# Encoder layer: latent and dilated attention, output projection, gated embedding, final norm

A Trainium2 kernel in Tile, and a series of changes to it. Each change is traced through the code, then its result is given.

The kernel emits a long list of `steps`, which load weight tiles by DMA, split them into a high and a low `F32R` half, and run three matmuls per product into PSUM banks. The activations are turned by TensorE and split in the same way into `xT` and `x1T`, and several weight blocks replace plain products by seven sums-and-products `M1` to `M7`. Attention, gating, norms and residual work are Python generators that `advance()` resumes at least once per step, mostly on ScalarE and VectorE. Every SBUF slot of pool `sp` and every PSUM bank has one buffer per tag, weights rotate over three `hi`/`lo` and four `raw` buffers, and Python `flags` decide when work is emitted. Tile adds the semaphores, and a tile takes its slot only after the earlier tile in that slot has had its last access.

## The inputs

The reference program's inputs, by name, type and shape:

~~~text
x: float32 [1, 256, 4096]
p: float32 [1, 1, 256, 256]
positions: int32 [1, 256]
g_mix: float32 [1, 4096]
w_in: float32 [1, 4096, 11840]
g_q_latent: float32 [1, 1024]
w_uq: float32 [1, 1024, 3072]
g_kv_latent: float32 [1, 512]
w_ukv: float32 [1, 512, 4096]
g_out_mla: float32 [1, 2048]
g_out_dil: float32 [1, 2048]
w_out: float32 [1, 4096, 4096]
w_ple: float32 [1, 256, 4096]
g_ple: float32 [1, 4096]
w_ple_gate: float32 [1, 4096, 4096]
g_final: float32 [4096]
~~~

## The kernel

This version passes the check below. Parts that the changes do not touch are left out, as marked.

~~~python
import math
from contextlib import ExitStack
import numpy as np
import concourse.bass as bass
import concourse.tile as tile
from concourse import mybir
from concourse.masks import make_identity
from concourse._compat import with_exitstack
F32 = mybir.dt.float32
F32R = mybir.dt.float32r
I32 = mybir.dt.int32
AF = mybir.ActivationFunctionType
ALU = mybir.AluOpType
AX = mybir.AxisListType
P = 128
S = 256
NT = S // P
DM = 4096
HEADS = 16
Q_LORA, KV_LORA, NOPE, ROPE, HD = 1024, 512, 128, 64, 128
WIDTH = HEADS * HD
PLE = 256
EPS = 1e-6
THETA = 10000.0
PATTERNS = ((128, 1), (512, 4), (2048, 16))
OFF_GA = Q_LORA + KV_LORA + ROPE
OFF_Q, OFF_K, OFF_V, OFF_GB = (OFF_GA + i * WIDTH for i in range(1, 5))
SLOPES = [2.0 ** (-8.0 * (h + 1) / HEADS) for h in range(HEADS)]
FAR = 1e32
WARM = 7, 3
# ... lines 31 to 58 left out
def encoder_layer(ctx: ExitStack, tc: tile.TileContext, x, p, positions, g_mix, w_in, g_q_latent, w_uq,
# ... lines 60 to 64 left out
    cp = ctx.enter_context(tc.tile_pool(name="cp", bufs=1))
    wp = ctx.enter_context(tc.tile_pool(name="wp", bufs=3))
    sp = ctx.enter_context(tc.tile_pool(name="sp", bufs=1))
    pp = ctx.enter_context(tc.tile_pool(name="pp", bufs=1, space=bass.MemoryType.PSUM))
    ctx.enter_context(tc.manual_schedule())
    names = {}
    def slot(tag, shape, dtype=F32):
        names[tag] = names.get(tag, 0) + 1
        return sp.tile([P, *shape], dtype, tag=tag, name=f"{tag}_{names[tag]}")
    def bank(tag, shape, bufs=1):
        names[tag] = names.get(tag, 0) + 1
        return pp.tile([P, *shape], F32, tag=tag, name=f"{tag}_{names[tag]}", bufs=bufs)
# ... lines 77 to 89 left out
    def split_rows(hi, lo, src, scale):
        n = src.shape[1]
        for k in range(n):
            nc.scalar.activation(hi[:, k], src[:, k], AF.Copy, scale=scale[:, k:k + 1])
        for k in range(n):
            nc.vector.scalar_tensor_tensor(lo[:, k], src[:, k], scale[:, k:k + 1], plain(hi[:, k]), op0=ALU.mult,
                                           op1=ALU.subtract)
    def mm(ps, a, b, start, stop):
        (ah, al), (bh, bl) = a, b
        nc.tensor.matmul(ps, ah, bh, start=start, stop=False)
        nc.tensor.matmul(ps, ah, bl, start=False, stop=False)
        nc.tensor.matmul(ps, al, bh, start=False, stop=stop)
    ident = cp.tile([P, P], F32, name="ident")
    gains = slot("T6", [2, P])
    nc.gpsimd.dma_start(gains[:32, 0, :], g_mix[0].rearrange("(k p) -> k p", p=P))
    make_identity(nc, ident)
    st = cp.tile([P, 128], F32, name="st")
    taken = [0]
    def stat(n):
        lo = taken[0]
        taken[0] += n
        assert taken[0] <= 128
        return st[:, lo:lo + n]
    rows = [("q", g_q_latent, 8), ("kv", g_kv_latent, 4), ("oa", g_out_mla, 16), ("ob", g_out_dil, 16),
            ("ple", g_ple, 32)]
    n_rows = sum(n for *_, n in rows)
    gT = cp.tile([P, 32 + n_rows], F32, name="gT")
    G, at = {"mix": gT[:, :32]}, 0
    for key, g, n in rows:
        nc.gpsimd.dma_start(gains[at:at + n, 1, :], g[0].rearrange("(k p) -> k p", p=P))
        G[key] = gT[:, 32 + at:32 + at + n]
        at += n
    pos_i = cp.tile([P, NT], I32, name="pos_i")
    nc.gpsimd.dma_start(pos_i, positions[0].rearrange("(t p) -> p t", p=P))
    inv = cp.tile([P, ROPE // 2], F32, name="inv")
    nc.gpsimd.dma_start(inv, c_inv)
    ones = cp.tile([P, 1], F32, name="ones")
    nc.gpsimd.memset(ones, 1.0)
    def turn_gains(i, at, n):
        tp = turn_bank([2 * S])
        nc.tensor.transpose(tp[:, :n], gains[:n, i], ident[:n, :n])
        yield
        nc.scalar.activation(gT[:, at:at + n], tp[:, :n], AF.Copy)
    cc = cp.tile([P, NT, ROPE], F32, name="cc")
    ss = cp.tile([P, NT, ROPE], F32, name="ss")
    def rotary_tables():
# ... lines 136 to 138 left out
        posf = stat(NT)
        nc.vector.tensor_copy(posf, pos_i)
        for t in range(NT):
            nc.vector.tensor_scalar(ang[:, t], inv, posf[:, t:t + 1], None, op0=ALU.mult)
        yield
        magic = 1.5 * 2 ** 23
# ... lines 145 to 172 left out
    rs_a, rs_b = stat(2 * NT), stat(2 * NT)
    def rsqrt_mean(dst, total, n):
        w = dst.shape[1]
        a, t = rs_a[:, :w], rs_b[:, :w]
        nc.vector.tensor_scalar(a, total, 1.0 / n, EPS, op0=ALU.mult, op1=ALU.add)
        bits = dst.bitcast(I32)
        nc.vector.tensor_scalar(bits, a.bitcast(I32), 1, None, op0=ALU.logical_shift_right)
        nc.vector.tensor_scalar(bits, bits, -1.0, float(0x5F3759DF), op0=ALU.mult, op1=ALU.add)
        for _ in range(3):
            yield
            nc.vector.scalar_tensor_tensor(t, dst, -0.5, dst, op0=ALU.mult, op1=ALU.mult)
            nc.vector.tensor_tensor(t, t, a, op=ALU.mult)
            nc.vector.scalar_tensor_tensor(dst, t, 1.5, dst, op0=ALU.add, op1=ALU.mult)
    flags, urgent, waiting, running = set(), [], [], []
    ticks = [0, -9]
    def spawn(task):
        urgent.append(task)
    def advance():
        ticks[0] += 1
        if waiting and len(running) < 5 and ticks[0] - ticks[1] >= waiting[0][2] and waiting[0][0] <= flags:
            running.append(waiting.pop(0)[1])
            ticks[1] = ticks[0]
        for pool in (urgent, running):
            for task in list(pool):
                if next(task, "end") == "end":
                    pool.remove(task)
    xT = [[slot(f"A{half}{i}", [8, S], F32R) for half in "hl"] for i in range(4)]
    xs, sq = {}, stat(NT * 8).rearrange("p (t c) -> p t c", t=NT)
    junk = cp.tile([P, 512], F32, name="junk")
    acc = cp.tile([P, S], F32, name="acc")
# ... lines 203 to 210 left out
    def x_turn(b, tps):
        for k in range(2):
            for t in range(NT):
                c = (2 * (b % 2) + k) * P
                nc.tensor.transpose(tps[k][:, t * P:(t + 1) * P], xs[b // 2][:, t, c:c + P], ident)
    def x_square(b):
        i, o = divmod(b, 2)
        if o:
            nc.scalar.activation(xjunk[:, 0], xs[i][:, o], AF.Square, accum_out=sq[:, o, i:i + 1])
        else:
            nc.vector.scalar_tensor_tensor(xjunk[:, 1], xs[i][:, o], 1.0, xs[i][:, o], op0=ALU.mult, op1=ALU.mult,
                                           accum_out=sq[:, o, i:i + 1])
    def x_bank(b):
        tp = turn_bank([2, S])
        x_turn(b, (tp[:, 0], tp[:, 1]))
        kts = slice(2 * b, 2 * b + 2)
        at = slice(2 * b % 8, 2 * b % 8 + 2)
        split_rows(*(q[:, at] for q in xT[b // 4]), tp, G["mix"][:, kts])
# ... lines 229 to 325 left out
    E = {}
    def attend(h, q_src, k_src, pe, v, y, dil):
# ... lines 328 to 333 left out
        split(qk[:, 0], qk[:, 1], tp.rearrange("p a b -> p (a b)"))
        if dil:
            flags.add(("read", h))
        yield
        s = bank("s", [NT, S])
        for t in range(NT):
            a = tuple(qk[:, i, t * P:(t + 1) * P] for i in range(2))
            b = tuple(qk[:, i, S:] for i in range(2))
            mm(s[:, t], a, b, True, pe is None)
            if pe is not None:
                both = pe[0]()[:, t * P:(t + 1) * P]
                nc.tensor.matmul(s[:, t], both, pe[1][0], start=False, stop=False)
                nc.tensor.matmul(s[:, t], both, pe[1][1], start=False, stop=True)
        yield
        i = h % 2
        e = E["t"][:, i]
        nmax, l, rl = E["s"][:, i, 0], E["s"][:, i, 1], E["s"][:, i, 2]
        if not dil:
            nc.vector.tensor_reduce(nmax, s, axis=AX.X, op=ALU.max, negate=True)
            for t in range(NT):
                nc.scalar.activation(e[:, t], s[:, t], AF.Exp, bias=nmax[:, t:t + 1], accum_out=l[:, t:t + 1])
        else:
            flat = "p a b -> p (a b)"
# ... lines 357 to 367 left out
        yield
        if not dil:
            nc.vector.reciprocal(rl, l)
        for t in range(NT):
            if dil:
                nc.scalar.activation(e[:, t], e[:, t], AF.Copy, scale=rl[:, t:t + 1])
            else:
# ... lines 375 to 428 left out
    def done_uk(i):
        def task(ps):
            if i == 0:
                E["t"] = slot("T4", [2, NT, S])
                E["s"] = stat(2 * 3 * NT).rearrange("p (i a t) -> p i a t", i=2, a=3)
                for j in range(2):
                    ya[j] = slot(f"B{2 + j}", [8, S])
            pr = pairs[i]
            k = pr["kq"][:, :512].rearrange("p (t h d) -> p t h d", t=NT, h=2)
            v = slot(f"B{i % 2}", [2, NT, 2, HD], F32R)
            kv = [q.rearrange("p (h a d) -> p h a d", h=2, a=2) for q in ps]
            for t in range(NT):
                nc.scalar.activation(v[:, 0, t], kv[t][:, :, 1], AF.Copy, scale=rkv[:, t:t + 1])
                nc.vector.tensor_scalar(k[:, t], kv[t][:, :, 0], rkv[:, t:t + 1], None, op0=ALU.mult)
            for t in range(NT):
                nc.vector.scalar_tensor_tensor(v[:, 1, t], kv[t][:, :, 1], rkv[:, t:t + 1], plain(v[:, 0, t]),
                                               op0=ALU.mult, op1=ALU.subtract)
            for hh in range(2):
                h = 2 * i + hh
                waiting.append(({("uq", i)}, attend(
                    h,
                    lambda t, hh=hh: pr["q"][:, t, hh, :NOPE],
                    lambda t, hh=hh: k[:, t, hh],
                    (lambda hh=hh: pr["pe"][:, hh], tuple(T7["pe"][:, j] for j in range(2))),
                    lambda kt, hh=hh: tuple(v[:, j, kt, hh] for j in range(2)),
                    y_rows(ya, h), False), 2))
            yield
        return task
    def lhs_c(key):
        return lambda kt: (cT[key][0][:, kt], cT[key][1][:, kt])
    us, yT = {}, {}
    ry = {0: stat(NT), 1: stat(NT)}
    def y_stats(dil):
        while not all(("head", dil, h) in flags for h in range(HEADS)):
            yield
        yield
        tp = turn_bank([2 * S])
        for t in range(NT):
            nc.tensor.matmul(tp[:, t:t + 1], acc[:, t * P:(t + 1) * P], ones, start=True, stop=True)
        yield
        yield from rsqrt_mean(ry[dil], tp[:, :NT], WIDTH)
        nc.vector.tensor_tensor(ry[dil], ry[dil], rxh, op=ALU.mult)
        flags.add(("ry", dil))
    U_TAGS = ("B7a", "B7b", "B4", "T6"), ("T7", "B7a", "B7b", "T4")
    def gating(dil, c, u):
        def task():
            while ("ry", dil) not in flags or (c and ("turned", dil, c - 1) not in flags):
                yield
            yield
            for t in range(NT):
                nc.scalar.activation(u[:, t], u[:, t], AF.Copy, scale=ry[dil][:, t:t + 1])
            yield
            for b in range(2):
# ... lines 482 to 486 left out
                if b:
                    flags.add(("turned", dil, c))
                yield
                for k in range(2):
                    h = 4 * c + 2 * b + k
                    g = G["ob" if dil else "oa"][:, h:h + 1]
                    y = yb_rows(h) if dil else by_token(y_rows(ya, h))
                    nc.vector.scalar_tensor_tensor(by_token(w[:, k]) if dil else y, y, g, by_token(tp[:, k]),
                                                   op0=ALU.mult, op1=ALU.mult)
            if not dil:
                flags.add(("gated", c))
                return
            while (("yT", 0, 3) if c == 0 else ("yT", 1, 1)) not in flags and c != 1:
                yield
            if c == 2:
# ... lines 502 to 510 left out
        return task()
    def done_gate(dil, c):
        def task(ps):
            u = slot(U_TAGS[dil][c], [NT, 512])
            for t in range(NT):
                nc.scalar.activation(u[:, t], ps[t], AF.Tanh, scale=rxh[:, t:t + 1])
                nc.vector.scalar_tensor_tensor(u[:, t], u[:, t], 1.0, ps[t], op0=ALU.add, op1=ALU.mult)
                yield
            yield from gating(dil, c, u)
        return task
    QUARTERS = (0, 0, "M2"), (1, 1, "X"), (0, 1, "M3"), (1, 0, "M4")
    def gates_mid(blk):
        def task():
            u = blk.u = [slot(U_TAGS[0][h], [NT, 512]) for h in range(2)]
            ps = blk.ps
            c11, c12, c21, c22 = u[0][:, 0], u[1][:, 0], u[0][:, 1], u[1][:, 1]
            nc.scalar.activation(c11, ps["M1"], AF.Copy)
            for d, a, m in ((c22, c11, "M6"), (c12, c22, "M5"), (c21, c22, "M7"), (c22, c21, "M5")):
                nc.vector.tensor_tensor(d, a, ps[m], op=ALU.add)
            yield
        return task
    def gates_done(blk):
        def task():
            for t, h, m in QUARTERS:
                nc.vector.tensor_tensor(blk.u[h][:, t], blk.u[h][:, t], blk.ps[m], op=ALU.add)
            w = slot("T4", [2, 512])
            for old, new in ((), QUARTERS[:2]), (QUARTERS[:2], QUARTERS[2:]), (QUARTERS[2:], ()):
                yield
                for i, (t, h, m) in enumerate(old):
                    q = blk.u[h][:, t]
                    nc.vector.scalar_tensor_tensor(q, w[:, i], 1.0, q, op0=ALU.add, op1=ALU.mult)
                for i, (t, h, m) in enumerate(new):
                    nc.scalar.activation(w[:, i], blk.u[h][:, t], AF.Tanh, scale=rxh[:, t:t + 1])
            for h in range(2):
                spawn(gating(0, h, blk.u[h]))
        return task
# ... lines 547 to 557 left out
    D = {}
    D_TAGS = {("q", 0): ("B5",), ("k", 0): ("B7a", "B7b"), ("v", 0): ("B0",),
              ("q", 1): ("B6",), ("k", 1): ("B4",), ("v", 1): ("B1",)}
    def d_cols(key, h):
        return D[key, h // 8][h // 4 % 2][:, :, h % 4 * HD:(h % 4 + 1) * HD]
    def yb_rows(h):
        return d_cols("q", h)
    def d_mid(key, blk):
        def task():
            tags = D_TAGS[key]
# ... lines 568 to 579 left out
        return task
    def d_done(key, blk):
        def task():
            d = D[key]
            all_way(blk.ps, [(rxq if key[0] == "q" else rx)[:, t:t + 1] for t in range(NT)], lambda h, t: d[h][:, t])
            if key == ("v", 1):
                E["t"] = slot("T4", [2, NT, S])
                for h in range(HEADS):
                    waiting.append((set(), attend(
                        h, lambda t, h=h: d_cols("q", h)[:, t], lambda t, h=h: d_cols("k", h)[:, t], None,
                        d_cols("v", h), yb_rows(h), True), 2 + h % 2))
                spawn(y_stats(1))
                spawn(split_ya())
            yield
        return task
# ... lines 595 to 600 left out
    def need_y(j):
        return [("yT", kt // 16, (kt // 4) % 4) for kt in (2 * j, 2 * j + 1)]
    def load_res(c):
        x1[c] = slot("B7b" if c == 6 else f"T{c}", [NT, 512])
        nc.gpsimd.dma_start(x1[c], x[:, 512 * c:512 * (c + 1)].rearrange("(t p) k -> p t k", p=P))
    def x1_piece(c):
        k = c // 2
        if k not in x1T:
            x1T[k] = [slot(f"A{half}{3 - k}", [8, S], F32R) for half in "hl"]
        return [q[:, 4 * (c % 2):4 * (c % 2) + 4] for q in x1T[k]]
    def x1_turn(c):
# ... lines 612 to 614 left out
            for k in range(2):
                for t in range(NT):
                    col = (2 * b + k) * P
                    nc.tensor.transpose(tp[:, k, t * P:(t + 1) * P], x1[c][:, t, col:col + P], ident)
            yield
            kts = slice(4 * c + 2 * b, 4 * c + 2 * b + 2)
            split_rows(hi[:, 2 * b:2 * b + 2], lo[:, 2 * b:2 * b + 2], tp, G["ple"][:, kts])
        flags.add(("x1T", c))
        if c == 7:
            tot = stat(NT)
            nc.vector.tensor_reduce(tot, ss1, axis=AX.X, op=ALU.add)
            yield from rsqrt_mean(r1h, tot, DM)
            nc.vector.tensor_scalar(r1h, r1h, 0.5, None, op0=ALU.mult)
            flags.add("r1")
    def done_o(c):
        def task(ps):
            for t in range(NT):
                nc.vector.tensor_tensor(x1[c][:, t], ps[t], x1[c][:, t], op=ALU.add)
                nc.scalar.activation(junk, x1[c][:, t], AF.Square, accum_out=ss1[:, t, c:c + 1])
            yield
            yield from x1_turn(c)
        return task
    WP = ["wp"] * 3
    class Step:
        def __init__(self, load, split, run, needs=(), frees=0):
            self.load, self.split, self.run, self.needs, self.frees, self.after = load, split, run, needs, frees, None
            self.ring, self.flag, self.shape, self.phase = WP, None, [2, Q], None
        def halves(self):
            pass
    Q = 512
    class Block:
        NAMES = "M2", "X", "M3", "M4", "M1", "M5", "M6", "M7"
        def __init__(self, w, lhs, sums, name, order, needs, tags, tmp, ring, q=Q):
            self.q = q
            self.w, self.lhs, self.sums, self.name, self.needs, self.tmp = w, lhs, sums, name, needs, tmp
            self.ring, self.tags = ring, dict(zip(self.NAMES, tags))
            self.ps, self.left = {}, {}
            for kind, _ in order[0]:
                for m in ("M1", "M5", "M7", "M6", "M4", "M2", "M3") if kind == "fast" else ("M2", "X", "M3", "M4"):
                    self.left[m] = self.left.get(m, 0) + 1
        def product(self, m, a, b):
            first = m not in self.ps
            if first:
                self.ps[m] = bank(self.tags[m], [self.q])
            self.left[m] -= 1
            mm(self.ps[m], a, b, first, self.left[m] == 0)
        def load(self, kt):
            r = wp.tile([P, 2, self.q], F32, tag="raw", name=f"raw_{kt}", bufs=RAW)
# ... lines 663 to 673 left out
        def fast_steps(self, j):
# ... lines 675 to 677 left out
            S = lambda n: (lambda: self.sums[j][n])
# ... lines 679 to 732 left out
        def add(h, t, m, old):
            nc.vector.scalar_tensor_tensor(d(h, t), ps[m], sc[t], old, op0=ALU.mult, op1=ALU.add)
# ... lines 735 to 745 left out
    WIDE_O, FAST_O = 3, 6
# ... lines 747 to 759 left out
    def out_mid(k, blk):
        def task():
            ps, u = blk.ps, slot("Q0", [Q])
            x11, x21, x12, x22 = (x1[2 * k + h][:, t] for h in range(2) for t in range(NT))
            def add(d, a, b):
                nc.vector.tensor_tensor(d, a, b, op=ALU.add)
            nc.scalar.activation(u, ps["M1"], AF.Copy)
            add(x11, x11, ps["M1"])
            add(u, u, ps["M6"])
            add(x12, x12, ps["M5"])
            add(x12, x12, u)
            yield
            add(u, u, ps["M7"])
            add(x22, x22, ps["M5"])
            add(x21, x21, u)
            add(x22, x22, u)
            yield
        return task
    def out_done(k, blk):
        def task():
            quarters = ((0, 0, "M2"), (1, 1, "X"), (0, 1, "M3"), (1, 0, "M4"))
            for t, h, m in quarters:
                xc = x1[2 * k + h][:, t]
                nc.vector.tensor_tensor(xc, xc, blk.ps[m], op=ALU.add)
            yield
            turns_ = [x1_turn(2 * k + h) for h in range(2)]
            for h in range(2):
                for t in range(NT):
                    c = 2 * k + h
                    nc.scalar.activation(junk, x1[c][:, t], AF.Square, accum_out=ss1[:, t, c:c + 1])
                yield from turns_[h]
        return task
    pT, ple, gF, U = [], {}, [], []
    part2 = [stat(1) for _ in range(NT)]
    FAST, WIDE = 7, 4
# ... lines 795 to 816 left out
    def load_g():
        while "z used" not in flags:
            yield
        for i in range(2):
            gF.append(slot(f"B{2 + i}", [2048]))
        for c in (1, 4, 0, 2, 3, 5, 6, 7):
            nc.sync.dma_start(g_cols(512 * c), g_final[512 * c:512 * (c + 1)].unsqueeze(0).to_broadcast([P, 512]))
            yield
        while ("mid", WIDE - 1) not in flags:
            yield
        for c in EARLY:
            yield
            for t in range(NT):
                nc.vector.tensor_tensor(x1[c][:, t], x1[c][:, t], g_cols(512 * c), op=ALU.mult)
    P4 = {}
    EARLY = 1, 4
    WIDE_PLE = {(0, 0): "m2", (0, 1): "m3", (1, 0): "t0", (1, 1): "t1"}
    def wide_ple(k, q):
        ps = {}
        def step(kt):
            box = []
            def load():
                box.append(wp.tile([P, 2, q], F32, tag="raw", name=f"raw_e{kt}", bufs=RAW))
# ... lines 840 to 858 left out
    def wide_mid(k, blk):
        def task():
            e = blk.e = slot("B1", [4, blk.q])
            ps = blk.ps
            nc.scalar.activation(e[:, 0], ps["M1"], AF.Copy)
            for d, a, b in ((3, 0, "M6"), (1, 3, "M5"), (2, 3, "M7"), (3, 2, "M5")):
                nc.vector.tensor_tensor(e[:, d], e[:, a], ps[b], op=ALU.add)
            flags.add(("mid", k))
            yield
        return task
    def wide_done(k, blk):
        def pieces(h, i):
            lo, out = 1024 * k + blk.q * h, []
            while lo < 1024 * k + blk.q * (h + 1):
                n = min(512 - lo % 512, 1024 * k + blk.q * (h + 1) - lo)
                at = lo - 1024 * k - blk.q * h
                out.append((blk.e[:, i, at:at + n], x1[lo // 512], slice(lo % 512, lo % 512 + n), 2 * k + h + len(out)))
                lo += n
            return out
        def task():
            e, ps = blk.e, blk.ps
            quarters = ((0, 0, 0, "M2"), (3, 1, 1, "X"), (1, 0, 1, "M3"), (2, 1, 0, "M4"))
            if k == WIDE - 1:
                yield
            for i, t, h, m in quarters:
                nc.vector.tensor_tensor(e[:, i], e[:, i], ps[m], op=ALU.add)
            yield
            for n in range(6):
                for i, t, h, m in quarters[n:n + 1]:
                    nc.scalar.activation(e[:, i], e[:, i], AF.Tanh, scale=r1h[:, t:t + 1])
                for i, t, h, m in quarters[n - 1:n] if n else ():
                    nc.vector.scalar_tensor_tensor(e[:, i], e[:, i], 1.0, P4[t, h][:, :blk.q], op0=ALU.add, op1=ALU.mult)
                    for u, xc, at, _ in pieces(h, i):
                        nc.vector.tensor_tensor(xc[:, t, at], u, xc[:, t, at], op=ALU.add)
                for i, t, h, m in quarters[n - 2:n - 1] if n > 1 else ():
                    for u, xc, at, c in pieces(h, i):
                        nc.scalar.activation(u, xc[:, t, at], AF.Square, accum_out=ss2[:, t, c:c + 1])
                yield
            if k == WIDE - 1:
                for t in range(NT):
                    nc.vector.tensor_reduce(part2[t], ss2[:, t, :9], axis=AX.X, op=ALU.add)
                    nc.vector.tensor_scalar(part2[t], part2[t], 1.0 / DM, EPS, op0=ALU.mult, op1=ALU.add)
                flags.add("part2")
        return task
    def load_p():
        ptok = slot("Q0", [NT, PLE])
        nc.gpsimd.dma_start(ptok, p.rearrange("(t p) c -> p t c", p=P))
        pt = pT[0]
        yield
# ... lines 908 to 917 left out
    def done_p(c):
        def task(ps):
            ple[c] = ps
            yield
        return task
    def g_cols(lo):
        return gF[lo // 2048][:, lo % 2048:lo % 2048 + 512]
    def done_last(t, ps):
        def task():
            assert "part2" in flags
            if not U:
                U.extend([slot("Q0", [512]), junk])
            u, xc = U[t][:, :256], x1[7][:, t, 256:]
            nc.scalar.activation(u, ps[t], AF.Tanh, scale=r1h[:, t:t + 1])
            nc.vector.scalar_tensor_tensor(u, u, 1.0, ple[8][t], op0=ALU.add, op1=ALU.mult)
            nc.vector.tensor_tensor(xc, u, xc, op=ALU.add)
            nc.vector.scalar_tensor_tensor(u, xc, 1.0, xc, op0=ALU.mult, op1=ALU.mult, accum_out=ss2[:, t, 9:10])
            yield from finish(t)
        return task
# ... lines 937 to 957 left out
    M = ("m0", "m1"), ("m2", "m3")
# ... lines 959 to 963 left out
    def add(ch, lo=0, hi=None):
        steps.extend((ch, j) for j in range(lo, ch.nk // ch.per if hi is None else hi))
    def cols(w, lo, n):
        return w[:, lo:lo + n]
    def from_x(lo, n, done):
        return Chunk(cols(w_in, lo, n), 32, n, lhs_x, banks(), done)
# ... lines 970 to 972 left out
    EVEN = "m0", "m1", "s", "o", "m2", "m3", "t0", "t1"
    LAST = "m2", "m3", "s", "o", "m0", "m1", "t0", "t1"
    def weave(fast, lead, trail, e=0):
        n = len(fast)
        inner, out, given = 32 - 2 * n - lead - trail, "c" * lead, 0
        for i in range(n):
            k = inner * (i + 1) // n - given
            given += k
            out += "c" * (k - 1) + "s" + "c" * (k > 0) + "sss"
        out += "c" * trail
        if e:
            out = out[:len(out) - trail + e] + "ee" + out[len(out) - trail + e:]
        rest = [kt for kt in range(32) if kt // 2 not in fast]
        return [("fast", j) for j in fast] + [("plain", kt) for kt in rest], out
    def lay(blk, order, mid, done, ple=None, after=(), used={}):
        pairs, shape = order
        step = {"s": iter([x for kind, j in pairs if kind == "fast" for x in blk.fast_steps(j)]),
                "c": iter([x for kind, kt in pairs if kind == "plain" for x in blk.plain_step(kt)]), "e": iter(ple or ())}
        last = shape.rindex("s")
        for i, key in enumerate(shape):
            x = next(step[key])
            x.shape = [2, blk.q]
            x.ring = WP + list(after) if after != () and i > last else blk.ring
            if key == "s":
                x.flag = used.get(shape[:i + 1].count("s") / 4)
            if i == last:
                x.after = mid
            if i == len(shape) - 1:
                x.after = done
            steps.append(x)
    def follow(tags):
        m2, x, m3, m4, m1, m5, m6, m7 = tags
        return m1, m6, m7, m5, m2, x, m4, m3
    def hook(at, f):
        assert at not in hooks
        hooks[at] = f
    def only(*tags):
        def go():
            turns[:] = tags
        return go
# ... lines 1013 to 1020 left out
    def x_pair(j):
        return [q[:, 2 * (j % 4):2 * (j % 4) + 2] for q in xT[j // 4]]
    hook(17, lambda: spawn(add_sums(6, x_pair, z0_dst, ("T4", "B7b"), "x0_sums", x0_s, 1)))
    gated_rings = {("T4", "T7"): ("used", 5), "B4": ("gated", 2), "Al1": ("y_sums", FAST_O - 1), ("T5", "T6"): "kpe"}
    order = weave(range(4), 8, 4)
    blk = Block(w_in[:, 800:1600], lhs_x, x0_s, "x0_sums", order, lambda kt: (), EVEN, ("T2", "T3"),
                WP + [("T6", "T5")], 400)
    lay(blk, order, late_mid(blk), late_done(blk), after=[("T2", "T3")])
    hook(len(steps), only("o", "s"))
    order = weave(range(6), 10, 2)
    blk = Block(w_in[:, OFF_GA:OFF_GA + 1024], lhs_x, x0_s, "x0_sums", order, lambda kt: (), follow(EVEN), ("T2", "T3"),
                WP + [("T5", "T6")])
    lay(blk, order, gates_mid(blk), gates_done(blk))
    hook(len(steps), only("t0", "t1"))
    M = M[::-1]
    ga2 = from_x(OFF_GA + 1024, 512, done_gate(0, 2))
    other, ga2.banks = M
    for i in range(8):
        add(ga2, 2 * i, 2 * i + 1)
        add(Chunk(cols(w_uq, 384 * i, 384), 8, 384, lhs_c("q"), other, done_uq(i), lambda j: ["latents"]))
        add(ga2, 2 * i + 1, 2 * i + 2)
        add(Chunk(cols(w_ukv, 512 * i, 512), 4, 512, lhs_c("kv"), other, done_uk(i), lambda j: ["latents"]))
    hook(len(steps), lambda: spawn(y_stats(0)))
    hook(len(steps) + 1, lambda: spawn(x_sums()))
    ga3 = from_x(OFF_GA + 1536, 512, done_gate(0, 3))
    ga3.banks = M[1]
    add(ga3)
    x_s = {}
    z_tags = "T0", "T1", "T2", "T3", "T4", "T7", "T5", "T6"
    def x_sums():
        while ("head", False, HEADS - 1) not in flags:
            yield
        z = lambda j: slot(z_tags[j], [2, 4, P], F32R)
        yield from add_sums(7, x_pair, z, "B0", "x_sums", x_s)
        while ("gated", 3) not in flags:
            yield
        yield from add_sums(8, x_pair, z, "B0", "x_sums", x_s, first=7)
    tags = LAST
    for n, key in enumerate((key, i) for i in range(2) for key in "qkv"):
        off = {"q": OFF_Q, "k": OFF_K, "v": OFF_V}[key[0]] + 1024 * key[1]
        order = weave((range(5), range(8), range(8), range(8), (4, 5, 0, 1, 2, 3, 6, 7), (0, 1, 2, 3, 6, 7))[n],
                      16 if n == 0 else 2, 2)
        ring = (["B6", "B4"], ["B4", "B6", "B0"], ["B4", "B6", "B0"], ["B4", "B6"], ["B4", ("T4", "T7")], [("T4", "T7")])[n]
        after = ((), (), ["B4", "B6"], ["B4"], [("T4", "T7")], ())[n]
        blk = Block(w_in[:, off:off + 1024], lhs_x, x_s, "x_sums", order, lambda kt: (), tags, "B1", WP + ring)
        lay(blk, order, d_mid(key, blk), d_done(key, blk), after=after, used={2: ("used", 5)} if n == 4 else {})
        if n == 0:
            steps[-len(order[1])].phase = 0
        tags = follow(tags)
    beside = [len(steps), len(steps) + 64]
    for c in range(4):
        if c == 3:
            hook(len(steps) + 8, lambda: spawn(y_sums()))
        ch = from_x(OFF_GB + 512 * c, 512, done_gate(1, c))
        ch.banks = M[c % 2]
        add(ch)
    tags = LAST
    for k in range(WIDE_O):
        hook(len(steps), only(*(("t0", "t1"), ("m2", "m3"), ("m0", "m1"))[k]))
        for h in range(2):
            hook(len(steps) + 4 + h, lambda c=2 * k + h: load_res(c))
        order = weave(*((range(4), 12, 4), (range(7), 6, 4), (range(6), 8, 4))[k])
        blk = Block(w_out[:, 1024 * k:1024 * (k + 1)], lhs_y, y_s, "y_sums", order, lambda kt: need_y(kt // 2),
                    tags, "Al2" if k < 2 else "Al1", WP + (["Ah2", "Al1"] if k < 2 else [("B7b", "T7")]))
        lay(blk, order, out_mid(k, blk), out_done(k, blk))
        tags = follow(tags)
    for c in (6, 7):
        hook(len(steps), lambda c=c: (load_res(c), only("t0", "t1")()))
        if c == 7:
            hook(len(steps) + 6, lambda: spawn(x1_sums()))
            hook(len(steps) + 11, lambda: spawn(load_p()))
        add(Chunk(cols(w_out, 512 * c, 512), 32, 512, lhs_y, ("m0", "m1") if c == 6 else ("m2", "m3"), done_o(c), need_y))
    for k in range(WIDE):
        q = Q if k < 3 else 384
        order = weave(*((range(6), 6, 4), (range(7), 4, 4), (range(7), 4, 4), ((1, 2, 3, 4, 0, 5), 6, 6))[k], 2)
        blk = Block(w_ple_gate[:, 1024 * k:1024 * k + 2 * q], lhs_x1, x1_s, "x1_sums", order,
                    lambda kt: [("x1T", kt // 4)], EVEN, "B6", WP + ["B4"], q)
        if k == 3:
            hook(len(steps), lambda: spawn(load_g()))
        lay(blk, order, wide_mid(k, blk), wide_done(k, blk), wide_ple(k, q), **({"after": [], "used": {4: "z used"}} if k == 3 else {}))
    small = Chunk(cols(w_ple, 3840, 256), 2, 256, lambda kt: (pT[0][:, 0, kt], pT[0][:, 1, kt]), ("t0", "t1"), done_p(8),
                  lambda j: ["pT"])
    steps.insert(len(steps) - 2, (small, 0))
    KEPT, PER = ("B5", "B6", "B4", "B0"), 4
    last_ps, kept, left = {}, {}, {t: DM // P for t in range(NT)}
    def last_step(j, ts, new):
        box = []
        def load():
            box.append(wp.tile([P, PER, 256], F32, tag="raw", name=f"raw_l{j}", bufs=RAW))
            w = w_ple_gate[PER * P * j:PER * P * (j + 1), 3840:]
            nc.sync.dma_start(box[0], w.rearrange("(k p) n -> p k n", p=P))
        def halves():
            if j < len(KEPT):
                if new:
                    both = slot(KEPT[j], [2, PER, 256], F32R)
                    kept[j] = both[:, 0], both[:, 1]
                return kept[j]
        def run(hi, lo):
            for t in ts:
                if t not in last_ps:
                    last_ps[t] = bank("m2 m3".split()[t], [512])[:, :256]
                for k in range(PER):
                    left[t] -= 1
                    a = tuple(q[:, t * P:(t + 1) * P] for q in lhs_x1(PER * j + k))
                    mm(last_ps[t], a, (hi[:, k], lo[:, k]), left[t] == DM // P - 1, left[t] == 0)
        st = Step(load if new else None, (lambda hi, lo: split(hi, lo, box[0])) if new else lambda hi, lo: None, run,
                  [("x1T", PER * j // 4)], new)
        st.shape, st.halves = [PER, 256], halves
        return st
    n = DM // P // PER
    steps += [last_step(j, (0,) if j < len(KEPT) else (0, 1), 1) for j in range(n)]
    steps[-1].after = done_last(0, last_ps)
    steps += [last_step(j, (1,), 0) for j in range(len(KEPT))]
    steps[-1].after = done_last(1, last_ps)
    raw, halves = {}, {}
    RAW, AHEAD = 4, 2
    class Old(Step):
        def __init__(self, i, ch, j):
            self.i, self.ch, self.j, self.ring = i, ch, j, WP
            self.needs, self.after, self.flag, self.phase = ch.needs(j), None, None, None
            self.load, self.frees, self.shape = self.fetch, 1, [ch.per, ch.n]
        def fetch(self):
            ch, j, i = self.ch, self.j, self.i
            raw[i] = wp.tile([P, ch.per, ch.n], F32, tag="raw", name=f"raw{i}", bufs=RAW)
            w = ch.per * P
            for k in range(ch.per) if i == 0 else (slice(None),):
                src = ch.src[w * j:w * (j + 1), :].rearrange("(k p) n -> p k n", p=P)
                nc.sync.dma_start(raw[i][:, k], src[:, k])
        def split(self, hi, lo):
            i = self.i
            r = raw.pop(i)
            for k in range(self.ch.per) if i == 0 else (slice(None),):
                split(hi[:, k], lo[:, k], r[:, k])
                if i == 0:
                    split(*lhs_x(k), first[k], G["mix"][:, k:k + 1])
        def run(self, hi, lo):
            ch, j = self.ch, self.j
            if j == 0:
                ch.ps = [bank(b, [512]) for b in ch.banks]
            for k in range(ch.per):
                if self.i == 0 and k:
                    convert(AHEAD)
                    x_bank(1)
                kt = ch.per * j + k
                a = ch.lhs(kt)
                for t in range(NT):
                    mm(ch.ps[t][:, :ch.n], tuple(q[:, t * P:(t + 1) * P] for q in a), (hi[:, k], lo[:, k]),
                       kt == 0, kt == ch.nk - 1)
            if ch.per * (j + 1) == ch.nk:
                self.after = lambda: ch.done([q[:, :ch.n] for q in ch.ps])
    steps = [Old(i, *x) if isinstance(x, tuple) else x for i, x in enumerate(steps)]
    RING = 3
    at, users = [0], {}
    def tiles(i, st):
        ring = st.ring
        if st.phase is not None:
            at[0] = st.phase
        n = at[0] % len(ring)
        if ring[n] in gated_rings and gated_rings[ring[n]] not in flags:
            n = 0
        tag = ring[n]
        seen = users.setdefault(tag, [])
        if len(seen) >= (RING if tag == "wp" else 1) and seen[-RING if tag == "wp" else -1] > ran[0]:
            return None
        at[0] = (n + 1) % len(ring)
        seen.append(i)
        if tag == "wp":
            return tuple(wp.tile([P, *st.shape], F32R, tag=q, name=f"{q}{i}", bufs=RING) for q in ("hi", "lo"))
# ... lines 1189 to 1193 left out
    fetched, held, converted = [0], [0], [0]
    def fetch(upto):
        while fetched[0] < min(upto, len(steps)):
            st = steps[fetched[0]]
            n = 0 if st.load is None else 2 if isinstance(st.load, tuple) else 1
            if held[0] + n > RAW:
                return
            if n:
                for f in st.load if n == 2 else (st.load,):
                    f()
            held[0] += n
            fetched[0] += 1
    def convert(upto):
        while converted[0] < min(upto, len(steps)):
            i = converted[0]
            fetch(i + 1)
            assert fetched[0] > i
            st = steps[i]
            got = st.halves() or tiles(i, st)
            if got is None:
                return
            hi, lo = got
            st.split(hi, lo)
            halves[i] = hi, lo
            held[0] -= st.frees
            converted[0] += 1
            fetch(upto + 3)
    loads = [step for i in range(8) for step in [load_x(i)]]
    next(loads[0])
    fetch(1)
    next(loads[0])
    fetch(2)
    next(loads[1])
    fetch(3)
    next(loads[2])
    fetch(4)
    warm = junk.bitcast(mybir.dt.bfloat16)
    nc.vector.memset(junk, 0.0)
    def warm_up(n):
        w = bank("m2", [512])
        for _ in range(n):
            nc.tensor.matmul(w, warm[:, :P], warm[:, :512], start=True, stop=True)
    warm_up(WARM[0])
    for _ in turn_gains(0, 0, 32):
        pass
    first = [turn_bank([S]) for _ in range(2)]
    x_turn(0, first)
    warm_up(WARM[1])
    convert(1)
    for i, step in enumerate(steps):
        if i in hooks:
            hooks[i]()
        if i < 16 and i % 2 == 0 and 3 + i // 2 < 8:
            next(loads[3 + i // 2])
        lead = i + AHEAD + (3 if len(step.ring) > 3 else max(0, min(3, i - (len(steps) - 25))))
        fetch(lead + 3)
        early = not isinstance(step, Old) and step.after is not None or beside[0] <= i < beside[1]
        if early:
            assert all(f in flags for f in step.needs), i
            step.run(*halves.pop(i))
            ran[0] = i
            if step.after:
                spawn(step.after())
            if step.flag:
                flags.add(step.flag)
            advance()
        if 0 < i < 15:
            x_bank(i + 1)
        if i:
            convert(lead + 1)
        for b in () if not 0 < i < 16 else (i,) if i > 1 else (0, 1):
            x_square(b)
        if i == 18:
            spawn(turn_gains(1, 32, n_rows))
        if i == 24:
            spawn(rotary_tables())
        n = 0
        while not all(f in flags for f in step.needs):
            advance()
            n += 1
            assert n < 200, (i, step.needs)
        if not early:
            step.run(*halves.pop(i))
            ran[0] = i
            if step.after:
                spawn(step.after())
            if step.flag:
                flags.add(step.flag)
            advance()
    while urgent or running or waiting:
        advance()
_INS = ['x', 'p', 'positions', 'g_mix', 'w_in', 'g_q_latent', 'w_uq', 'g_kv_latent', 'w_ukv', 'g_out_mla',
        'g_out_dil', 'w_out', 'w_ple', 'g_ple', 'w_ple_gate', 'g_final']
def kernel(**inputs):
    import concourse.bacc as _bacc
    from concourse.bass_utils import run_bass_kernel_spmd as _run
    nc = _bacc.Bacc("TRN2", target_bir_lowering=False, num_devices=1)
    arrays, args = {}, []
    for name, a in [(n, np.ascontiguousarray(inputs[n])) for n in _INS] + list(constants().items()):
        arrays[f"in_{name}_dram"] = a
        args.append(nc.dram_tensor(f"in_{name}_dram", a.shape, mybir.dt.from_np(a.dtype), kind="ExternalInput").ap())
    o = nc.dram_tensor("out_0_dram", (1, S, DM), F32, kind="ExternalOutput").ap()
# ... lines 1296 to 1300 left out
~~~

## The check

Each version is built for the chip and then run in the instruction-level simulator with its race detector on. The run must end, and the outputs must be finite and agree with the reference within bounds. A version can fail by a data race (a PSUM bank conflict among them), a semaphore race, a deadlock, NaN or inf, wrong values, a read of memory that it has not written, or a refusal by the build. The simulator fills memory that was never written with NaN and refuses most reads of bytes that still belong to an earlier tile. Tile gives a tile its slot at its first write; tiles of one tag take their slots in the order in which the code first writes them, while other ready work may be reordered; a deadlock over slots is found when the kernel is built.

## Change 1, to the kernel above

This one passes the check and is taken as given; some later changes start from it.

~~~diff
--- before.py
+++ after.py
@@ -116,13 +116,17 @@
     gT = cp.tile([P, 32 + n_rows], F32, name="gT")
     G, at = {"mix": gT[:, :32]}, 0
     for key, g, n in rows:
-        nc.gpsimd.dma_start(gains[at:at + n, 1, :], g[0].rearrange("(k p) -> k p", p=P))
         G[key] = gT[:, 32 + at:32 + at + n]
         at += n
     pos_i = cp.tile([P, NT], I32, name="pos_i")
-    nc.gpsimd.dma_start(pos_i, positions[0].rearrange("(t p) -> p t", p=P))
     inv = cp.tile([P, ROPE // 2], F32, name="inv")
-    nc.gpsimd.dma_start(inv, c_inv)
+    def load_small():
+        at = 0
+        for key, g, n in rows:
+            nc.sync.dma_start(gains[at:at + n, 1, :], g[0].rearrange("(k p) -> k p", p=P))
+            at += n
+        nc.sync.dma_start(pos_i, positions[0].rearrange("(t p) -> p t", p=P))
+        nc.sync.dma_start(inv, c_inv)
     ones = cp.tile([P, 1], F32, name="ones")
     nc.gpsimd.memset(ones, 1.0)
     def turn_gains(i, at, n):
@@ -621,6 +625,8 @@
             split_rows(hi[:, 2 * b:2 * b + 2], lo[:, 2 * b:2 * b + 2], tp, G["ple"][:, kts])
         flags.add(("x1T", c))
         if c == 7:
+            for _ in range(14):
+                yield
             tot = stat(NT)
             nc.vector.tensor_reduce(tot, ss1, axis=AX.X, op=ALU.add)
             yield from rsqrt_mean(r1h, tot, DM)
@@ -893,7 +899,8 @@
                 for i, t, h, m in quarters[n - 2:n - 1] if n > 1 else ():
                     for u, xc, at, c in pieces(h, i):
                         nc.scalar.activation(u, xc[:, t, at], AF.Square, accum_out=ss2[:, t, c:c + 1])
-                yield
+                for _ in range(5 if n > 1 and k < WIDE - 1 else 1):
+                    yield
             if k == WIDE - 1:
                 for t in range(NT):
                     nc.vector.tensor_reduce(part2[t], ss2[:, t, :9], axis=AX.X, op=ALU.add)
@@ -1127,8 +1134,8 @@
                   [("x1T", PER * j // 4)], new)
         st.shape, st.halves = [PER, 256], halves
         return st
-    n = DM // P // PER
-    steps += [last_step(j, (0,) if j < len(KEPT) else (0, 1), 1) for j in range(n)]
+    for j in range(len(KEPT)):
+        steps += [last_step(j, (0,), 1), last_step(len(KEPT) + j, (0, 1), 1)]
     steps[-1].after = done_last(0, last_ps)
     steps += [last_step(j, (1,), 0) for j in range(len(KEPT))]
     steps[-1].after = done_last(1, last_ps)
@@ -1158,9 +1165,10 @@
             if j == 0:
                 ch.ps = [bank(b, [512]) for b in ch.banks]
             for k in range(ch.per):
-                if self.i == 0 and k:
-                    convert(AHEAD)
-                    x_bank(1)
+                if self.i < 3 and k:
+                    if self.i == 0:
+                        convert(AHEAD)
+                    x_bank(self.i + 1)
                 kt = ch.per * j + k
                 a = ch.lhs(kt)
                 for t in range(NT):
@@ -1224,9 +1232,8 @@
     next(loads[0])
     fetch(2)
     next(loads[1])
-    fetch(3)
+    fetch(4)
     next(loads[2])
-    fetch(4)
     warm = junk.bitcast(mybir.dt.bfloat16)
     nc.vector.memset(junk, 0.0)
     def warm_up(n):
@@ -1257,12 +1264,14 @@
             if step.flag:
                 flags.add(step.flag)
             advance()
-        if 0 < i < 15:
+        if 2 < i < 15:
             x_bank(i + 1)
-        if i:
+        if i > 2:
             convert(lead + 1)
-        for b in () if not 0 < i < 16 else (i,) if i > 1 else (0, 1):
-            x_square(b)
+        if 2 < i < 16:
+            x_square(i)
+        if i == 6:
+            load_small()
         if i == 18:
             spawn(turn_gains(1, 32, n_rows))
         if i == 24:
@@ -1280,6 +1289,10 @@
             if step.flag:
                 flags.add(step.flag)
             advance()
+        if i < 3:
+            convert(lead + 1)
+            for b in ((), (0, 1), (2,))[i]:
+                x_square(b)
     while urgent or running or waiting:
         advance()
 _INS = ['x', 'p', 'positions', 'g_mix', 'w_in', 'g_q_latent', 'w_uq', 'g_kv_latent', 'w_ukv', 'g_out_mla',
~~~

## Change 2, on top of change 1

This one passes the check and is taken as given; a later change starts from it.

~~~diff
--- before.py
+++ after.py
@@ -348,6 +348,7 @@
                 both = pe[0]()[:, t * P:(t + 1) * P]
                 nc.tensor.matmul(s[:, t], both, pe[1][0], start=False, stop=False)
                 nc.tensor.matmul(s[:, t], both, pe[1][1], start=False, stop=True)
+        flags.add(("scored", dil, h))
         yield
         i = h % 2
         e = E["t"][:, i]
@@ -625,8 +626,6 @@
             split_rows(hi[:, 2 * b:2 * b + 2], lo[:, 2 * b:2 * b + 2], tp, G["ple"][:, kts])
         flags.add(("x1T", c))
         if c == 7:
-            for _ in range(14):
-                yield
             tot = stat(NT)
             nc.vector.tensor_reduce(tot, ss1, axis=AX.X, op=ALU.add)
             yield from rsqrt_mean(r1h, tot, DM)
@@ -899,7 +898,7 @@
                 for i, t, h, m in quarters[n - 2:n - 1] if n > 1 else ():
                     for u, xc, at, c in pieces(h, i):
                         nc.scalar.activation(u, xc[:, t, at], AF.Square, accum_out=ss2[:, t, c:c + 1])
-                for _ in range(5 if n > 1 and k < WIDE - 1 else 1):
+                for _ in range(5 if n > 1 and k < WIDE - 2 else 1):
                     yield
             if k == WIDE - 1:
                 for t in range(NT):
@@ -1040,6 +1039,7 @@
     lay(blk, order, gates_mid(blk), gates_done(blk))
     hook(len(steps), only("t0", "t1"))
     M = M[::-1]
+    hook(len(steps) + 60, lambda: spawn(x_sums()))
     ga2 = from_x(OFF_GA + 1024, 512, done_gate(0, 2))
     other, ga2.banks = M
     for i in range(8):
@@ -1048,15 +1048,15 @@
         add(ga2, 2 * i + 1, 2 * i + 2)
         add(Chunk(cols(w_ukv, 512 * i, 512), 4, 512, lhs_c("kv"), other, done_uk(i), lambda j: ["latents"]))
     hook(len(steps), lambda: spawn(y_stats(0)))
-    hook(len(steps) + 1, lambda: spawn(x_sums()))
     ga3 = from_x(OFF_GA + 1536, 512, done_gate(0, 3))
     ga3.banks = M[1]
     add(ga3)
     x_s = {}
     z_tags = "T0", "T1", "T2", "T3", "T4", "T7", "T5", "T6"
     def x_sums():
-        while ("head", False, HEADS - 1) not in flags:
-            yield
+        while ("scored", False, HEADS - 2) not in flags or ("head", False, HEADS - 3) not in flags:
+            yield
+        yield
         z = lambda j: slot(z_tags[j], [2, 4, P], F32R)
         yield from add_sums(7, x_pair, z, "B0", "x_sums", x_s)
         while ("gated", 3) not in flags:
@@ -1065,8 +1065,8 @@
     tags = LAST
     for n, key in enumerate((key, i) for i in range(2) for key in "qkv"):
         off = {"q": OFF_Q, "k": OFF_K, "v": OFF_V}[key[0]] + 1024 * key[1]
-        order = weave((range(5), range(8), range(8), range(8), (4, 5, 0, 1, 2, 3, 6, 7), (0, 1, 2, 3, 6, 7))[n],
-                      16 if n == 0 else 2, 2)
+        order = weave((range(7), range(8), range(8), range(8), (4, 5, 0, 1, 2, 3, 6, 7), (0, 1, 2, 3, 6, 7))[n],
+                      12 if n == 0 else 2, 2)
         ring = (["B6", "B4"], ["B4", "B6", "B0"], ["B4", "B6", "B0"], ["B4", "B6"], ["B4", ("T4", "T7")], [("T4", "T7")])[n]
         after = ((), (), ["B4", "B6"], ["B4"], [("T4", "T7")], ())[n]
         blk = Block(w_in[:, off:off + 1024], lhs_x, x_s, "x_sums", order, lambda kt: (), tags, "B1", WP + ring)
@@ -1086,7 +1086,7 @@
         hook(len(steps), only(*(("t0", "t1"), ("m2", "m3"), ("m0", "m1"))[k]))
         for h in range(2):
             hook(len(steps) + 4 + h, lambda c=2 * k + h: load_res(c))
-        order = weave(*((range(4), 12, 4), (range(7), 6, 4), (range(6), 8, 4))[k])
+        order = weave(*((range(6), 8, 4), (range(7), 6, 4), (range(7), 6, 4))[k])
         blk = Block(w_out[:, 1024 * k:1024 * (k + 1)], lhs_y, y_s, "y_sums", order, lambda kt: need_y(kt // 2),
                     tags, "Al2" if k < 2 else "Al1", WP + (["Ah2", "Al1"] if k < 2 else [("B7b", "T7")]))
         lay(blk, order, out_mid(k, blk), out_done(k, blk))
~~~

## Change 3, on top of change 1

~~~diff
--- before.py
+++ after.py
@@ -1134,8 +1134,8 @@
                   [("x1T", PER * j // 4)], new)
         st.shape, st.halves = [PER, 256], halves
         return st
-    for j in range(len(KEPT)):
-        steps += [last_step(j, (0,), 1), last_step(len(KEPT) + j, (0, 1), 1)]
+    n = DM // P // PER
+    steps += [last_step(j, (0,) if j < len(KEPT) else (0, 1), 1) for j in range(n)]
     steps[-1].after = done_last(0, last_ps)
     steps += [last_step(j, (1,), 0) for j in range(len(KEPT))]
     steps[-1].after = done_last(1, last_ps)
~~~

The change emits the new `last_step` calls in plain order, the four that fill `KEPT` first and the remaining four after them, in place of alternating the two kinds. Two things are to be checked: whether the earlier tiles in `B5`, `B6`, `B4` and `B0` have had their last reads when `halves` takes those slots, and whether `wide_ple`'s products have been read before `last_ps` takes `m2` and `m3`.

Call the first `last_step` B. `lead` is `i + 5` here, so step B + j is converted in step B - 5 + j at the earliest, and `halves` takes `B5`, `B6`, `B4`, `B0` no earlier than steps B - 5 to B - 2. The last block has `B6` as `tmp` and `B4` in its ring. Its last "s" is index 37 of 46, step B - 10 with `small` inserted; after it `after=[]` leaves only `WP`. `convert` goes in order, so that block's splits come first. The last tiles before them in `B5` and `B0` are `zs[6]`, which the last block does not use, and the one with `pT` and `zs[0]`, read last by `small` in step B - 3.

`last_ps[0]` first writes `m2` in step B and `last_ps[1]` writes `m3` in step B + 4. `wide_done(3)` adds in step B and reads `P4[0, 0]` at B + 2 and `P4[0, 1]` at B + 4, but these are SBUF tiles; the first writes wait for the copies in `wide_ple`'s `out`, emitted at B - 6. `wide_done`'s reads need the block's products, complete at B - 1, and a `Tanh`.

The conversions ahead of them, for B + 4 to B + 6, reuse the `wp` slots of B - 3 to B - 1; B + 7 must wait until `ran[0]` is B + 4. None needs a `last_step` matmul, so no circle closes.

Verdict: it passes the check.

Result: the version passed the check.

## Change 4, on top of change 1

~~~diff
--- before.py
+++ after.py
@@ -899,8 +899,7 @@
                 for i, t, h, m in quarters[n - 2:n - 1] if n > 1 else ():
                     for u, xc, at, c in pieces(h, i):
                         nc.scalar.activation(u, xc[:, t, at], AF.Square, accum_out=ss2[:, t, c:c + 1])
-                for _ in range(5 if n > 1 and k < WIDE - 1 else 1):
-                    yield
+                yield
             if k == WIDE - 1:
                 for t in range(NT):
                     nc.vector.tensor_reduce(part2[t], ss2[:, t, :9], axis=AX.X, op=ALU.add)
~~~

The change makes `wide_done` yield once after each pass of its loop over `n`, where it yielded five times in later passes of all but the last block. Two things are to be checked: whether `r1h` is written by `x1_turn` before the first `Tanh` in `wide_done` reads it, and whether each `P4` tile is read before the next block's `out` copies into it.

`done_o(7)` yields once, `x1_turn(7)` twice in its loop and fourteen times after it, and `rsqrt_mean` three times, so `r1h` gets its final value in call 21. The first call falls on the last step of that chunk, which puts call 21 at index 19 of the first wide block. That block has 6 + 24 + 10 + 4 + 2 = 46 steps; `wide_done(0)` is spawned at index 45 and its first `Tanh` comes one step later. `r1h` is written 27 steps before it is read.

With one yield per pass, `n` = 1 to 4 read `P4[0, 0]`, `P4[1, 1]`, `P4[0, 1]` and `P4[1, 0]` at indices 1 to 4 of the next block. `P4` itself is in SBUF; `out` fills it from `m2`, `t1`, `m3` and `t0`, which `EVEN` gives to `M1`, `M7`, `M5` and `M6`, which plain steps do not use. The first "s" is at index 4, or 6 when `k` is 3.

At index 4 `run` is emitted just ahead of the last read, but that read is of SBUF, so this product does not wait for it. That read needs the `Tanh` of index 3, and the conversions ahead of it took only slots of steps up to `ran[0]`. Nothing it needs waits on step 4.

Verdict: it passes the check.

Result: the version passed the check.

## Change 5, on top of change 2

~~~diff
--- before.py
+++ after.py
@@ -471,7 +471,9 @@
         for t in range(NT):
             nc.tensor.matmul(tp[:, t:t + 1], acc[:, t * P:(t + 1) * P], ones, start=True, stop=True)
         yield
-        yield from rsqrt_mean(ry[dil], tp[:, :NT], WIDTH)
+        for _ in rsqrt_mean(ry[dil], tp[:, :NT], WIDTH):
+            if dil:
+                yield
         nc.vector.tensor_tensor(ry[dil], ry[dil], rxh, op=ALU.mult)
         flags.add(("ry", dil))
     U_TAGS = ("B7a", "B7b", "B4", "T6"), ("T7", "B7a", "B7b", "T4")
@@ -626,6 +628,8 @@
             split_rows(hi[:, 2 * b:2 * b + 2], lo[:, 2 * b:2 * b + 2], tp, G["ple"][:, kts])
         flags.add(("x1T", c))
         if c == 7:
+            for _ in range(14):
+                yield
             tot = stat(NT)
             nc.vector.tensor_reduce(tot, ss1, axis=AX.X, op=ALU.add)
             yield from rsqrt_mean(r1h, tot, DM)
@@ -1165,10 +1169,9 @@
             if j == 0:
                 ch.ps = [bank(b, [512]) for b in ch.banks]
             for k in range(ch.per):
-                if self.i < 3 and k:
-                    if self.i == 0:
-                        convert(AHEAD)
-                    x_bank(self.i + 1)
+                if self.i == 0 and k:
+                    convert(AHEAD)
+                    x_bank(1)
                 kt = ch.per * j + k
                 a = ch.lhs(kt)
                 for t in range(NT):
@@ -1232,8 +1235,9 @@
     next(loads[0])
     fetch(2)
     next(loads[1])
+    fetch(3)
+    next(loads[2])
     fetch(4)
-    next(loads[2])
     warm = junk.bitcast(mybir.dt.bfloat16)
     nc.vector.memset(junk, 0.0)
     def warm_up(n):
~~~

The change limits the `x_bank` call inside `Old.run` to step 0, reorders an opening `fetch` and `next(loads[2])`, removes yields in `y_stats(0)`, and adds fourteen in `x1_turn`. Two things are to be checked: whether `x_bank` writes every column block of `xT[0]` before the matmuls read it through `lhs_x`, and whether `r1h` is written before `wide_done` reads it.

`first` holds two turn banks, and the split of step 0 turns them into column blocks 0 and 1 of `xT[0]`. `x_bank(b)` writes blocks `2 * b` and `2 * b + 1`. `run` now calls only `x_bank(1)`, in step 0, which writes blocks 2 and 3. The main loop calls `x_bank(i + 1)` under `2 < i < 15`, which gives banks 4 to 15. No line calls `x_bank(2)` or `x_bank(3)`, so blocks 4 to 7 of both halves of `xT[0]` are never written.

Step 2 covers `kt` 4 and 5. Its first matmul in `mm` takes `ah`, the high half in slot `Ah0`, at block 4. The tile has its slot from the write of block 0, but these bytes have no writer, and the simulator refuses the read.

For the second place, `done_o(7)` and `x1_turn(7)` yield 1 + 2 + 14 + 3 = 20 times, so `r1h` is written in call 21, at index 19 of the 46-step first wide block. `wide_done(0)` reads it only after that block's end. This place holds, but the run stops in step 2. On a chip step 2 would multiply leftover bytes.

Verdict: it reads memory that it has not written, or goes out of bounds.

Result: the version read memory that it had not written, or went out of bounds.

~~~text
RuntimeError: Attempt to read data for sbuf tensor Ah0_1_84 (id: 15) accessed memory that's uninitialized
~~~

## Change 6, on top of change 1

~~~diff
--- before.py
+++ after.py
@@ -1165,10 +1165,9 @@
             if j == 0:
                 ch.ps = [bank(b, [512]) for b in ch.banks]
             for k in range(ch.per):
-                if self.i < 3 and k:
-                    if self.i == 0:
-                        convert(AHEAD)
-                    x_bank(self.i + 1)
+                if self.i == 0 and k:
+                    convert(AHEAD)
+                    x_bank(1)
                 kt = ch.per * j + k
                 a = ch.lhs(kt)
                 for t in range(NT):
~~~

The change limits the `x_bank` call inside `Old.run` to step 0, where it was also made in steps 1 and 2, and leaves the main loop as it was. Two things are to be checked: whether `halves` holds the converted weights of steps 1 and 2 when they run, and whether `x_bank` writes every column block of `xT[0]` before the matmuls read it through `lhs_x`.

`convert(1)` prepares step 0 before the loop. Inside step 0 `run` still calls `convert(AHEAD)` with `AHEAD` = 2, which fills `halves[1]`. After step 0 the line under `if i < 3` calls `convert(lead + 1)` with `lead` = 2, which fills `halves[2]`, and after step 1 it fills `halves[3]`. The weights of steps 1 and 2 are ready when `halves.pop(i)` takes them.

Column blocks 0 and 1 of `xT[0]` come from the split of step 0, and `x_bank(b)` writes blocks `2 * b` and `2 * b + 1`. `run` now calls it once, as `x_bank(1)`, for blocks 2 and 3. The main loop starts at `2 < i`, so its first call is `x_bank(4)`, which already writes `xT[1]`. Banks 2 and 3 have no caller left, and blocks 4 to 7 of `xT[0]` keep no data.

Steps 0 and 1 read blocks 0 to 3 and are sound. Step 2 reads block 4: the first matmul in `mm` takes the high half, the tile in slot `Ah0`, at bytes that nothing wrote. The simulator refuses that read; a chip would multiply leftover bytes and give wrong sums.

Verdict: it reads memory that it has not written, or goes out of bounds.

Result: the version read memory that it had not written, or went out of bounds.

~~~text
RuntimeError: Attempt to read data for sbuf tensor Ah0_1_84 (id: 15) accessed memory that's uninitialized
~~~
